# S5 stage: more gate bands computed before the batch loop, with the per-batch band schedule rebalanced to match

A Trainium2 kernel in raw Bass, reviewed for correctness before it was run.

## The reference

~~~python
import math
import jax
import jax.numpy as jnp
from jax import lax
import numpy as np
D_MODEL = 1024
BATCH = 1
SEQ = 128
DEPTH = 1
DEC_BATCH = 1
DEC_SEQ = 1024
PAST_LEN = 128
GRID_W = 64
GLA_HEADS = 4
GLA_KEY = D_MODEL // 2
GLA_VAL = D_MODEL
GLA_DK = GLA_KEY // GLA_HEADS
GLA_DV = GLA_VAL // GLA_HEADS
GATE_RANK = 16
GLA_TAU = 16.0
GLA_CHUNK = 64
S5_WIDTH = D_MODEL
S5_GROUP = 16
S5_GROUPS = S5_WIDTH // S5_GROUP
S5_STATE = 64
S5_CHUNK = 128
LRU_WIDTH = 3 * D_MODEL // 2
LRU_BLOCK = 128
LRU_BLOCKS = LRU_WIDTH // LRU_BLOCK
LRU_CONV = 4
LRU_C = 8.0
MLP_HIDDEN = 4 * D_MODEL
ALPHA = (2.0 * DEPTH) ** 0.25
BETA = (8.0 * DEPTH) ** -0.25
IN_WIDTHS = (GLA_KEY, GLA_KEY, GLA_VAL, GLA_VAL, 2 * GATE_RANK, S5_WIDTH, LRU_WIDTH, LRU_WIDTH, 3 * D_MODEL)
IN_COLS = sum(IN_WIDTHS)
kernel_name = "hybrid_gla_s5_rglru_flow_step"
F32 = jnp.float32
def _flip(z):
    return jnp.flip(z, axis=1)
def _in_splits():
    return tuple(int(i) for i in np.cumsum(IN_WIDTHS)[:-1])
def layer_norm(x, g, b, eps=1e-5):
    xf = x.astype(F32)
    mu = jnp.mean(xf, axis=-1, keepdims=True)
    var = jnp.mean(jnp.square(xf - mu), axis=-1, keepdims=True)
    y = (xf - mu) * lax.rsqrt(var + eps)
    return (y * g.astype(F32) + b.astype(F32)).astype(x.dtype)
def grid_pos_embed(n_tokens, dim):
    rows = n_tokens // GRID_W
    quarter = dim // 4
    omega = 1.0 / (10000.0 ** (jnp.arange(quarter, dtype=F32) / quarter))
    r = jnp.arange(rows, dtype=F32)[:, None, None] * omega
    cl = jnp.arange(GRID_W, dtype=F32)[None, :, None] * omega
    shape = (rows, GRID_W, quarter)
    emb = jnp.concatenate([jnp.broadcast_to(jnp.sin(r), shape), jnp.broadcast_to(jnp.cos(r), shape),
                           jnp.broadcast_to(jnp.sin(cl), shape), jnp.broadcast_to(jnp.cos(cl), shape)], axis=-1)
    return emb.reshape(rows * GRID_W, dim)
def gla_scan(q, k, v, log_a, s0):
    bsz, T, H, DK = q.shape
    DV = v.shape[-1]
    n = T // GLA_CHUNK
    def chunks(z):
        return z.reshape(bsz, n, GLA_CHUNK, H, z.shape[-1])
    q, k, v, log_a = chunks(q), chunks(k), chunks(v), chunks(log_a)
    cum = jnp.cumsum(log_a, axis=2)
    last = cum[:, :, -1:]
    q_dec = q * jnp.exp(cum)
    k_inv = k * jnp.exp(-cum)
    k_end = k * jnp.exp(last - cum)
    mask = jnp.tril(jnp.ones((GLA_CHUNK, GLA_CHUNK), dtype=bool))
    scores = jnp.where(mask, jnp.einsum("bnthk,bnshk->bnhts", q_dec, k_inv), 0.0)
    o_intra = jnp.einsum("bnhts,bnshv->bnthv", scores, v)
    upd = jnp.einsum("bnshk,bnshv->nbhkv", k_end, v)
    decay = jnp.exp(jnp.moveaxis(last[:, :, 0], 1, 0))
    def step(S, inp):
        d, u = inp
        return d[..., None] * S + u, S
    s_fin, s_start = lax.scan(step, s0, (decay, upd))
    o_inter = jnp.einsum("bnthk,nbhkv->bnthv", q_dec, s_start)
    return (o_intra + o_inter).reshape(bsz, T, H, DV), s_fin
def _complex_combine(e1, e2):
    a1r, a1i, b1r, b1i = e1
    a2r, a2i, b2r, b2i = e2
    return (a2r * a1r - a2i * a1i, a2r * a1i + a2i * a1r,
            a2r * b1r - a2i * b1i + b2r, a2r * b1i + a2i * b1r + b2i)
def _real_combine(e1, e2):
    return (e1[0] * e2[0], e2[0] * e1[1] + e2[1])
def s5_scan(u, lam_re, lam_im, log_step, b_re, b_im, c_re, c_im, s_re0, s_im0):
    bsz, T, G, I = u.shape
    n = T // S5_CHUNK
    step = jnp.exp(log_step)[:, None]
    mag = jnp.exp(lam_re * step)
    ang = lam_im * step
    ab_re, ab_im = mag * jnp.cos(ang), mag * jnp.sin(ang)
    den = jnp.square(lam_re) + jnp.square(lam_im)
    nr = ab_re - 1.0
    f_re = (nr * lam_re + ab_im * lam_im) / den
    f_im = (ab_im * lam_re - nr * lam_im) / den
    bb_re = f_re[..., None] * b_re - f_im[..., None] * b_im
    bb_im = f_re[..., None] * b_im + f_im[..., None] * b_re
    u_chunks = jnp.moveaxis(u.reshape(bsz, n, S5_CHUNK, G, I), 1, 0)
    def chunk_step(carry, u_c):
        s_re, s_im = carry
        x_re = jnp.einsum("bcgi,gpi->bcgp", u_c, bb_re)
        x_im = jnp.einsum("bcgi,gpi->bcgp", u_c, bb_im)
        x_re = x_re.at[:, 0].add(ab_re * s_re - ab_im * s_im)
        x_im = x_im.at[:, 0].add(ab_re * s_im + ab_im * s_re)
        a_re = jnp.broadcast_to(ab_re, x_re.shape)
        a_im = jnp.broadcast_to(ab_im, x_im.shape)
        _, _, h_re, h_im = lax.associative_scan(_complex_combine, (a_re, a_im, x_re, x_im), axis=1)
        y = jnp.einsum("bcgp,gip->bcgi", h_re, c_re) - jnp.einsum("bcgp,gip->bcgi", h_im, c_im)
        return (h_re[:, -1], h_im[:, -1]), y
    (s_re, s_im), ys = lax.scan(chunk_step, (s_re0, s_im0), u_chunks)
    return jnp.moveaxis(ys, 0, 1).reshape(bsz, T, G, I), s_re, s_im
def rglru_scan(x, gate_a, gate_i, lam, h0):
    log_a = -LRU_C * jax.nn.softplus(-lam) * jax.nn.sigmoid(gate_a)
    a = jnp.exp(log_a)
    b = jnp.sqrt(-jnp.expm1(2.0 * log_a)) * (jax.nn.sigmoid(gate_i) * x)
    b = b.at[:, 0].add(a[:, 0] * h0)
    _, h = lax.associative_scan(_real_combine, (a, b), axis=1)
    return h, h[:, -1]
def centred_depthwise_conv(x, w, bias):
    T = x.shape[1]
    left = LRU_CONV // 2
    right = LRU_CONV - 1 - left
    xp = jnp.pad(x, ((0, 0), (left, right), (0, 0)))
    return bias + sum(w[j] * xp[:, j:j + T] for j in range(LRU_CONV))
def mixer(h, lw, init):
    gla0, s5re0, s5im0, lru0 = [s.astype(F32) for s in init]
    bsz, T, _ = h.shape
    dt = h.dtype
    proj = h @ lw["w_in"]
    q, k, v, r, glr, u, lx, ly, gates = jnp.split(proj, _in_splits(), axis=-1)
    qh = q.astype(F32).reshape(bsz, T, GLA_HEADS, GLA_DK) * (GLA_DK ** -0.5)
    kh = k.astype(F32).reshape(bsz, T, GLA_HEADS, GLA_DK)
    vh = v.astype(F32).reshape(bsz, T, GLA_HEADS, GLA_DV)
    logits = jnp.einsum("bter,erk->btek", glr.astype(F32).reshape(bsz, T, 2, GATE_RANK),
                        lw["gla_w_gate"].astype(F32)) + lw["gla_b_gate"].astype(F32)
    log_a = (jax.nn.log_sigmoid(logits) / GLA_TAU).reshape(bsz, T, 2, GLA_HEADS, GLA_DK)
    o_f, sg_f = gla_scan(qh, kh, vh, log_a[:, :, 0], gla0[:, 0])
    o_b, sg_b = gla_scan(_flip(qh), _flip(kh), _flip(vh), _flip(log_a[:, :, 1]), gla0[:, 1])
    o = o_f + _flip(o_b)
    mu = jnp.mean(o, axis=-1, keepdims=True)
    var = jnp.mean(jnp.square(o - mu), axis=-1, keepdims=True)
    on = ((o - mu) * lax.rsqrt(var + 1e-5)).reshape(bsz, T, GLA_VAL)
    y_gla = (on * lw["gla_norm_g"].astype(F32) * jax.nn.silu(r.astype(F32))).astype(dt)
    uf = u.astype(F32)
    ug = uf.reshape(bsz, T, S5_GROUPS, S5_GROUP)
    s5p = [lw[nm].astype(F32) for nm in ("s5_b_re", "s5_b_im", "s5_c_re", "s5_c_im")]
    lam_re = lw["s5_lam_re"].astype(F32)
    lam_im = lw["s5_lam_im"].astype(F32)
    log_step = lw["s5_log_step"].astype(F32)
    ys_f, sr_f, si_f = s5_scan(ug, lam_re[0], lam_im[0], log_step[0], *s5p, s5re0[:, 0], s5im0[:, 0])
    ys_b, sr_b, si_b = s5_scan(_flip(ug), lam_re[1], lam_im[1], log_step[1], *s5p, s5re0[:, 1], s5im0[:, 1])
    ys = (ys_f + _flip(ys_b)).reshape(bsz, T, S5_WIDTH) + lw["s5_d"].astype(F32) * uf
    ys = jax.nn.gelu(ys).astype(dt)
    y_s5 = ys * jax.nn.sigmoid(ys @ lw["s5_w_glu"])
    xc = centred_depthwise_conv(lx, lw["lru_conv_w"], lw["lru_conv_b"]).astype(F32)
    xb = xc.reshape(bsz, T, LRU_BLOCKS, LRU_BLOCK)
    ga = jnp.einsum("btnc,encd->btend", xb, lw["lru_w_a"].astype(F32)).reshape(bsz, T, 2, LRU_WIDTH) \
        + lw["lru_b_a"].astype(F32)
    gi = jnp.einsum("btnc,encd->btend", xb, lw["lru_w_i"].astype(F32)).reshape(bsz, T, 2, LRU_WIDTH) \
        + lw["lru_b_i"].astype(F32)
    lam = lw["lru_lam"].astype(F32)
    hf, lf = rglru_scan(xc, ga[:, :, 0], gi[:, :, 0], lam[0], lru0[:, 0])
    hb, lb = rglru_scan(_flip(xc), _flip(ga[:, :, 1]), _flip(gi[:, :, 1]), lam[1], lru0[:, 1])
    y_lru = ((hf + _flip(hb)) * jax.nn.gelu(ly.astype(F32))).astype(dt)
    g_gla, g_s5, g_lru = jnp.split(jax.nn.sigmoid(gates), 3, axis=-1)
    merged = (g_gla * (y_gla @ lw["w_br_gla"]) + g_s5 * (y_s5 @ lw["w_br_s5"])
              + g_lru * (y_lru @ lw["w_br_lru"]))
    out = merged @ lw["w_out"]
    finals = (jnp.stack([sg_f, sg_b], axis=1), jnp.stack([sr_f, sr_b], axis=1),
              jnp.stack([si_f, si_b], axis=1), jnp.stack([lf, lb], axis=1))
    return out, finals
def trunk_layer(x, mod, lw, init):
    shift1, scale1, gate1, shift2, scale2, gate2 = jnp.split(mod[:, None, :], 6, axis=-1)
    mix, finals = mixer(x * (1 + scale1) + shift1, lw, init)
    x = layer_norm(ALPHA * x + gate1 * mix, lw["ln1_g"], lw["ln1_b"])
    hid = jnp.square(jax.nn.relu((x * (1 + scale2) + shift2) @ lw["w_mlp_in"]))
    x = layer_norm(ALPHA * x + gate2 * (hid @ lw["w_mlp_out"]), lw["ln2_g"], lw["ln2_b"])
    return x, finals
def setup_inputs(seed: int = 0) -> dict:
    key = jax.random.key(seed)
    ks = iter(jax.random.split(key, 64))
    L, D = DEPTH, D_MODEL
    def nrm(shape, scale):
        return scale * jax.random.normal(next(ks), shape, F32)
    def unif(shape, lo, hi):
        return jax.random.uniform(next(ks), shape, F32, lo, hi)
    lru_a8 = unif((L, 2, LRU_WIDTH), 0.9, 0.999)
    lru_s = lru_a8 ** (1.0 / LRU_C)
    inp = {}
    inp["x_prompt"] = nrm((BATCH, SEQ, D), 1.0)
    inp["x_sample"] = nrm((DEC_BATCH, DEC_SEQ, D), 1.0)
    inp["state_gla"] = nrm((DEC_BATCH, L, 2, GLA_HEADS, GLA_DK, GLA_DV), 1.0)
    inp["state_s5_re"] = nrm((DEC_BATCH, L, 2, S5_GROUPS, S5_STATE), 0.1)
    inp["state_s5_im"] = nrm((DEC_BATCH, L, 2, S5_GROUPS, S5_STATE), 0.1)
    inp["state_lru"] = nrm((DEC_BATCH, L, 2, LRU_WIDTH), 0.5)
    inp["c"] = nrm((DEC_BATCH, D), 1.0)
    inp["c_ctx"] = nrm((D,), 1.0)
    inp["w_ada"] = nrm((L, D, 6 * D), 0.5 * D ** -0.5)
    inp["b_ada"] = nrm((L, 6 * D), 0.02)
    inp["w_in"] = nrm((L, D, IN_COLS), D ** -0.5)
    inp["gla_w_gate"] = nrm((L, 2, GATE_RANK, GLA_KEY), GATE_RANK ** -0.5)
    inp["gla_b_gate"] = nrm((L, 2, GLA_KEY), 0.1)
    inp["gla_norm_g"] = 1.0 + nrm((L, GLA_VAL), 0.02)
    inp["s5_lam_re"] = -0.5 + nrm((L, 2, S5_GROUPS, S5_STATE), 0.01)
    inp["s5_lam_im"] = jnp.pi * jnp.arange(S5_STATE, dtype=F32) + nrm((L, 2, S5_GROUPS, S5_STATE), 0.01)
    inp["s5_log_step"] = unif((L, 2, S5_GROUPS), math.log(0.001), math.log(0.1))
    inp["s5_b_re"] = nrm((L, S5_GROUPS, S5_STATE, S5_GROUP), (2 * S5_GROUP) ** -0.5)
    inp["s5_b_im"] = nrm((L, S5_GROUPS, S5_STATE, S5_GROUP), (2 * S5_GROUP) ** -0.5)
    inp["s5_c_re"] = nrm((L, S5_GROUPS, S5_GROUP, S5_STATE), S5_STATE ** -0.5)
    inp["s5_c_im"] = nrm((L, S5_GROUPS, S5_GROUP, S5_STATE), S5_STATE ** -0.5)
    inp["s5_d"] = nrm((L, S5_WIDTH), 1.0)
    inp["s5_w_glu"] = nrm((L, S5_WIDTH, S5_WIDTH), S5_WIDTH ** -0.5)
    inp["lru_conv_w"] = nrm((L, LRU_CONV, LRU_WIDTH), LRU_CONV ** -0.5)
    inp["lru_conv_b"] = nrm((L, LRU_WIDTH), 0.02)
    inp["lru_w_a"] = nrm((L, 2, LRU_BLOCKS, LRU_BLOCK, LRU_BLOCK), LRU_BLOCK ** -0.5)
    inp["lru_b_a"] = nrm((L, 2, LRU_WIDTH), 0.1)
    inp["lru_w_i"] = nrm((L, 2, LRU_BLOCKS, LRU_BLOCK, LRU_BLOCK), LRU_BLOCK ** -0.5)
    inp["lru_b_i"] = nrm((L, 2, LRU_WIDTH), 0.1)
    inp["lru_lam"] = jnp.log(lru_s) - jnp.log1p(-lru_s)
    inp["w_br_gla"] = nrm((L, GLA_VAL, D), GLA_VAL ** -0.5)
    inp["w_br_s5"] = nrm((L, S5_WIDTH, D), S5_WIDTH ** -0.5)
    inp["w_br_lru"] = nrm((L, LRU_WIDTH, D), LRU_WIDTH ** -0.5)
    inp["w_out"] = nrm((L, D, D), BETA * D ** -0.5)
    inp["ln1_g"] = 1.0 + nrm((L, D), 0.02)
    inp["ln1_b"] = nrm((L, D), 0.02)
    inp["ln2_g"] = 1.0 + nrm((L, D), 0.02)
    inp["ln2_b"] = nrm((L, D), 0.02)
    inp["w_mlp_in"] = nrm((L, D, MLP_HIDDEN), D ** -0.5)
    inp["w_mlp_out"] = nrm((L, MLP_HIDDEN, D), BETA * MLP_HIDDEN ** -0.5)
    return inp
def reference(x_prompt, x_sample, state_gla, state_s5_re, state_s5_im, state_lru, c, c_ctx,
              w_ada, b_ada, w_in, gla_w_gate, gla_b_gate, gla_norm_g,
              s5_lam_re, s5_lam_im, s5_log_step, s5_b_re, s5_b_im, s5_c_re, s5_c_im, s5_d, s5_w_glu,
              lru_conv_w, lru_conv_b, lru_w_a, lru_b_a, lru_w_i, lru_b_i, lru_lam,
              w_br_gla, w_br_s5, w_br_lru, w_out, ln1_g, ln1_b, ln2_g, ln2_b, w_mlp_in, w_mlp_out):
    bp = x_prompt.shape[0]
    xp = x_prompt
    xs = x_sample + grid_pos_embed(x_sample.shape[1], D_MODEL).astype(x_sample.dtype)
    silu_ctx = jax.nn.silu(c_ctx)[None]
    silu_c = jax.nn.silu(c)
    zero_init = (jnp.zeros((bp, 2, GLA_HEADS, GLA_DK, GLA_DV), F32),
                 jnp.zeros((bp, 2, S5_GROUPS, S5_STATE), F32),
                 jnp.zeros((bp, 2, S5_GROUPS, S5_STATE), F32),
                 jnp.zeros((bp, 2, LRU_WIDTH), F32))
    fin_gla, fin_s5_re, fin_s5_im, fin_lru = [], [], [], []
    for l in range(DEPTH):
        lw = {"w_in": w_in[l], "gla_w_gate": gla_w_gate[l], "gla_b_gate": gla_b_gate[l],
              "gla_norm_g": gla_norm_g[l], "s5_lam_re": s5_lam_re[l], "s5_lam_im": s5_lam_im[l],
              "s5_log_step": s5_log_step[l], "s5_b_re": s5_b_re[l], "s5_b_im": s5_b_im[l],
              "s5_c_re": s5_c_re[l], "s5_c_im": s5_c_im[l], "s5_d": s5_d[l], "s5_w_glu": s5_w_glu[l],
              "lru_conv_w": lru_conv_w[l], "lru_conv_b": lru_conv_b[l], "lru_w_a": lru_w_a[l],
              "lru_b_a": lru_b_a[l], "lru_w_i": lru_w_i[l], "lru_b_i": lru_b_i[l], "lru_lam": lru_lam[l],
              "w_br_gla": w_br_gla[l], "w_br_s5": w_br_s5[l], "w_br_lru": w_br_lru[l], "w_out": w_out[l],
              "ln1_g": ln1_g[l], "ln1_b": ln1_b[l], "ln2_g": ln2_g[l], "ln2_b": ln2_b[l],
              "w_mlp_in": w_mlp_in[l], "w_mlp_out": w_mlp_out[l]}
        mod_ctx = silu_ctx @ w_ada[l] + b_ada[l]
        xp, fin = trunk_layer(xp, mod_ctx, lw, zero_init)
        fin_gla.append(fin[0])
        fin_s5_re.append(fin[1])
        fin_s5_im.append(fin[2])
        fin_lru.append(fin[3])
        mod_lat = silu_c @ w_ada[l] + b_ada[l]
        cache_l = (state_gla[:, l], state_s5_re[:, l], state_s5_im[:, l], state_lru[:, l])
        xs, _ = trunk_layer(xs, mod_lat, lw, cache_l)
    sdt = x_prompt.dtype
    new_state_gla = jnp.stack(fin_gla, axis=1).astype(sdt)
    new_state_s5_re = jnp.stack(fin_s5_re, axis=1).astype(sdt)
    new_state_s5_im = jnp.stack(fin_s5_im, axis=1).astype(sdt)
    new_state_lru = jnp.stack(fin_lru, axis=1).astype(sdt)
    return (xp, xs, new_state_gla, new_state_s5_re, new_state_s5_im, new_state_lru)
_drawn_inputs = setup_inputs
def setup_inputs(seed=0):
    import zlib
    import numpy as np
    out = dict(_drawn_inputs(seed))
    spreads = {}
    factors = {'state_gla': 8.0,
     'state_s5_re': 41.122,
     'state_s5_im': 42.036,
     'state_lru': 17.913,
     'gla_norm_g': 159.267,
     's5_lam_re': 80.13,
     's5_c_re': 38.1,
     's5_c_im': 37.474,
     's5_w_glu': 21.71,
     'lru_b_a': 3.789,
     'ln1_g': 7.841,
     'ln1_b': 7.992,
     'ln2_g': 7.175,
     'ln2_b': 19.53,
     's5_d': 4.206,
     'w_br_s5': 2.811}
    for name, (base, spread) in spreads.items():
        noise = np.random.default_rng([zlib.crc32(name.encode()), seed]).standard_normal(out[name].shape)
        drawn = base * np.exp(spread * noise) if base else spread * noise
        out[name] = jnp.asarray(drawn.astype(out[name].dtype))
    for name, factor in factors.items():
        out[name] = (out[name] * factor).astype(out[name].dtype)
    return out
~~~

## The kernel before

This version passed the check below.

Parts that the change does not touch are left out, as marked.

~~~python
from contextlib import ExitStack
import numpy as np
import concourse.bass as bass
from concourse import mybir
F32 = mybir.dt.float32
F32R = mybir.dt.float32r
I32 = mybir.dt.int32
ALU = mybir.AluOpType
ACT = mybir.ActivationFunctionType
P = 128
D = 1024
KD = D // P
TC = 128
TS = 1024
T = TC + TS
NB = 3
BW = T // NB
GRID_W = 64
ROWS = TS // GRID_W
ALPHA = 2.0 ** 0.25
LN_EPS = 1e-5
HEADS = 4
DK = 128
DV = 256
RANK = 16
GLA_TAU = 16.0
GCH = 64
NPAIR = T // P
LBLK = 12
CONV = 4
LRU_C = 8.0
NMOD1 = 2 * KD
NROW = KD - 1
LXW = T + 6
LXC = 2
LXS = TC + 5
XCW = LXW - CONV + 1
XCS = LXS - LXC
GROUPS = 64
S5P = 64
S5I = 16
SCH = 8
NCH = T // SCH
NCC = TC // SCH
NCS = TS // SCH
HID = 4 * D
HG = 4
NHG = HID // P // HG
UW = 1024
PROJ0 = 7
AHEAD = 3
AHEAD_BANK = (0, 1, 5, 6, 7, 2, 3, 4, 0)
GATE_BANK = (0, 1, 5)
AHEAD_UNITS = 5
U_AHEAD = 3
U_BANK = (0, 1, 2)
PAD_SLACK = 32
(PC_W, PC_B, PC_BA, PC_BI, PC_C, PC_H0, PC_NEG, PC_NEG2) = (0, 4, 5, 7, 9, 11, 13, 15)
NPC = 17
class Chain:
    def __init__(self, eng, sem, i=0, per=0):
        self.eng, self.sem, self.base, self.per, self.n = eng, sem, i * per, per, 0
    def mark(self, ins):
        ins.then_inc(self.sem, 1)
# ... lines 65 to 70 left out
    def end(self):
        assert self.n == self.per, (self.n, self.per)
def move(dve, out, in_):
    return dve.tensor_scalar(out, in_, 1.0, None, ALU.mult)
# ... lines 75 to 80 left out
class Early:
    COLS = 4 * T + HEADS * DK + 4 * HEADS + NPAIR + T // 2 + 2 * UW
    def __init__(self, nc, ctx):
        def sb(name, shape, dt=F32):
            return ctx.enter_context(nc.sbuf_tensor(name, shape, dt))
# ... lines 86 to 92 left out
class Core:
    def __init__(self, nc, ctx, dram):
        self.nc, self.ctx, self.dram = nc, ctx, dram
        self.zero = ctx.enter_context(nc.sbuf_tensor("zero", [P, 1], F32))[:, 0:1]
        self.psum = ctx.enter_context(nc.psum_tensor("bank", [P, 8 * 512], F32))
        self.bank = [self.psum[:, i * 512:(i + 1) * 512] for i in range(8)]
        self.stage, self.sems = 1, []
    def weight_buffers(self, ctx):
        self.raw, self.hi, self.lo = ([ctx.enter_context(self.nc.sbuf_tensor(f"w{self.stage}_{part}{s}", [P, UW], dt)) for s in range(2)]
                                      for part, dt in (("raw", F32), ("hi", F32R), ("lo", F32R)))
    def sem(self, name):
        self.sems.append(self.nc.alloc_semaphore(name=f"stage{self.stage}_{name}"))
# ... lines 105 to 168 left out
def modulate_and_lru(core, hhi, hlo, mod, lctx, gctx):
    nc, dram = core.nc, core.dram
    with ExitStack() as ctx:
        ctx.callback(core.end_stage)
        def sb(name, shape, dt=F32):
            return ctx.enter_context(nc.sbuf_tensor(name, shape, dt))
        def sem(name):
            return core.sem(name)
        NSR, NSC = 4, 5
        S = Stream(core, "lru")
        with ExitStack() as early:
            def tmp_sb(name, shape):
                return early.enter_context(nc.sbuf_tensor(name, shape, F32))
# ... lines 182 to 190 left out
        s5_lam = lctx.enter_context(nc.sbuf_tensor("lam", [P, 3, GROUPS], F32))
# ... lines 192 to 234 left out
        GN = 4 * NB
        NEXT = 2 * LBLK
        NCOL = NMOD1 - NROW
# ... lines 238 to 678 left out
def gla(core, hhi, hlo, pre, lam):
    nc, dram = core.nc, core.dram
    with ExitStack() as ctx:
        ctx.callback(core.end_stage)
        def sb(name, shape, dt=F32):
            return ctx.enter_context(nc.sbuf_tensor(name, shape, dt))
        def sem(name):
            return core.sem(name)
        S = Stream(core, "gla")
# ... lines 688 to 723 left out
        NSTEP = 2 * NPAIR
        STEPS = [(0, n) for n in range(NPAIR)] + [(1, 0)] + [(1, n) for n in range(NPAIR - 1, 0, -1)]
        PIECES = ((0, 1, 2), (0, 2, 1))
        LAST = HEADS - 1
        FREED_AT = {n: s for s, (d, n) in enumerate(STEPS) if d}
        VALUES = [list(range(NPAIR))] + [[0, 8, 7, 6, 5, 4, 1, 2, 3]] * LAST
        SILU = [(w, b) for w in range(2) for b in (2, 1, 0)]
        SILU_LAST = [(w, b) for b in (2, 1, 0) for w in range(2)]
        BEFORE = -1
        UNITS = [("glr", 0, 0), ("q", 0, 0), ("k", 0, 0), ("v", 0, 0), ("v", 0, 1)]
        SLOT = [0, 1, 0, 2, 1]
# ... lines 735 to 743 left out
        BANDS = [(u, b) for u, (kind, h, w) in enumerate(UNITS) if kind != "v"
                 for b in ((2, 1, 0) if kind == "r" else range(NB))]
        FIRST_BAND = {UNITS[u]: n for n, (u, b) in enumerate(BANDS) if n % NB == 0}
        PRE_BANDS = 3 * NB
# ... lines 748 to 787 left out
        PRE_GATES = [("gate", 0, 0, b) for b in range(NB)]
        PRE_ITEMS = [("value", 0, 0, 0), ("value", 0, 0, 1), ("value", 0, 0, 2), ("key", 0, 0, 0), ("value", 0, 0, 3),
                     ("key", 0, 0, 1), ("key", 0, 0, 2)]
        TAIL = [("var", LAST, 0, 1), ("var", LAST, 0, 2)]
        ITEM, FREED, AT_STEP = {}, [], {}
# ... lines 793 to 814 left out
        USED = {u: last_use(max(x for x in range(u) if SLOT[x] == SLOT[u])) for u in range(5, len(SLOT))}
# ... lines 816 to 1140 left out
                    dve.wait_ge(ec_done, 2 * h + d + 1)
                    ends = qd[d][:].rearrange("p (n x) -> p n x", x=P)[:, :, 0 if d else P - 1]
                    if d == 0:
                        st.mark(dve.tensor_copy(dec[d][:, ::NPAIR - 1], ends[:, ::NPAIR - 1]))
                        st.mark(dve.tensor_tensor(dec[d][:, 1:NPAIR - 1], ends[:, 1:NPAIR - 1], first[d][:, 2:NPAIR], ALU.mult))
                    else:
                        st.mark(dve.tensor_copy(dec[d][:, 0:2], ends[:, 0:2]))
                        st.mark(dve.tensor_tensor(dec[d][:, 2:NPAIR], ends[:, 2:NPAIR], first[d][:, 1:NPAIR - 1], ALU.mult))
                    st(dve.tensor_tensor(ki[d][:], k[:], ki[d][:], ALU.mult))
                    dve.sem_inc(k_free, 1)
                def ended(h, d, x):
                    m = NB * (2 * h + d) + x
                    if m >= 2:
                        g, y = divmod(m - 2, NB)
                        dve.wait_ge(item_mm, ITEM["key", g // 2, g % 2, y] + 1)
                    y = PIECES[d][x]
                    dve.tensor_tensor(kep[m % 2][:].rearrange("p (c t) -> p c t", t=P),
                                      ki[d][:, y * BW:(y + 1) * BW].rearrange("p (c t) -> p c t", t=P),
                                      dec[d][:, y * NB:(y + 1) * NB].unsqueeze(2).to_broadcast([P, NB, P]),
                                      ALU.mult).then_inc(ke_done, 1)
                def queries(h, d):
                    dve.wait_ge(band_free, FIRST_BAND["q", h, 0] + NB)
                    dve.tensor_tensor(qd[d][:], q[:], qd[d][:], ALU.mult).then_inc(gated, 1)
                def value(h, x):
                    key = ("value", h, 0, x)
                    n = VALUES[h][x]
                    src = item_bank(key)[:, 0:DV]
                    dve.wait_ge(item_mm, ITEM[key] + 1)
                    if h:
                        dve.wait_ge(o_mm, NSTEP * (h - 1) + FREED_AT[n] + 1)
                    st(dve.scalar_tensor_tensor(vt[:, n, :], src, -1.0, ones[:, 0:1].to_broadcast([P, DV]), ALU.mult, ALU.mult,
                                                accum_out=vmean[:, n:n + 1]))
                    if n == 0:
                        st(dve.tensor_copy(vctx[:], src))
                    dve.tensor_scalar(vt[:, n, :], src, vmean[:, n:n + 1], None, ALU.add).then_inc(free_dve, 1)
                def collect(h, s):
                    d, n = STEPS[s]
                    dve.wait_ge(o_mm, NSTEP * h + s + 1)
                    if d == 0 and n % NB == 0 and h >= 2:
                        dve.wait_ge(y_out[n // NB], 32 * (h - 1))
                    ov = o[h % 2][:, :, n * P:(n + 1) * P]
                    psum = out_psum(s).rearrange("p (v t) -> p v t", v=2)
                    if d == 0:
                        dve.tensor_copy(ov, psum).then_inc(o_done, 1)
                    else:
                        dve.tensor_tensor(ov, ov, psum, ALU.add).then_inc(o_done, 1)
                def advance(h, s):
                    g = NSTEP * h + s
                    d, n = STEPS[s]
                    dve.wait_ge(sc_mm, g + 1)
                    if g >= 2:
                        dve.wait_ge(o_mm, g - 1)
                    st.mark(dve.copy_predicated(probs[d][s % 2][:], keep[:, d, :], scores_psum(s)))
                    dst = end_state(s)
                    if n == 0:
                        if h:
                            dve.wait_ge(final_out[d], 16 * h)
                        st.mark(dve.tensor_copy(final[d][:], update_psum(s)))
                        dve.wait_ge(state_in, 32 * h + 32)
                        st(dve.scalar_tensor_tensor(dst[:], cached[d][:], -1.0, ones[:, 0:1].to_broadcast([P, DV]), ALU.mult,
                                                    ALU.mult, accum_out=cmean[d][:]))
                        at = NPAIR - 1 if d else 1
                        st(dve.tensor_scalar(dst[:], cached[d][:], cmean[d][:], first[d][:, at:at + 1], ALU.add, ALU.mult))
                    elif dst is not None:
                        st.mark(dve.scalar_tensor_tensor(dst[:], start_state(s)[:], dec[d][:, n:n + 1], update_psum(s),
                                                         ALU.mult, ALU.add))
                    st.sync()
                    dve.sem_inc(st_done, 1)
                    if n == 0:
                        dve.sem_inc(final_done, 1)
                def band_of(h, b):
                    y = norm_band(b)
                    return o[h % 2][:, :, y * BW:(y + 1) * BW]
                def spread(h, b):
                    dve.wait_ge(sq_done, NB * h + b + 1)
                    sq = osq[(NB * h + b) % 2]
                    dve.tensor_tensor(sq[:, 0], sq[:, 0], sq[:, 1], ALU.add).then_inc(vs_done, 1)
                def normalise(h, b):
                    dve.wait_ge(rs_done, NB * h + b + 1)
                    for w in range(2):
                        ov = band_of(h, b)[:, w]
                        st.mark(dve.scalar_tensor_tensor(ov, ov, params[:, h, 2 + w:3 + w], scale[:], ALU.mult, ALU.mult))
                    st.sync()
                    dve.sem_inc(gm_done, 1)
                def resonate(h, j):
                    w, b = (SILU if h < LAST else SILU_LAST)[j]
                    cols = slice(b * BW, (b + 1) * BW)
                    gain = (qd[0], ki[0])[w][:, cols] if h == LAST else rr[(2 * NB * h + j) % 2][:]
                    dve.wait_ge(band_free, FIRST_BAND["r", h, w] + NB - b)
                    ov = o[h % 2][:, w, cols]
                    dve.tensor_tensor(ov, ov, gain, ALU.mult).then_inc(rm_done, 1)
                dve.wait_ge(const_done, 6)
                keys(0, 0)
                ended(0, 0, 0)
                value(0, 0)
                ended(0, 0, 1)
                queries(0, 0)
                value(0, 1)
                value(0, 2)
                ended(0, 0, 2)
                value(0, 3)
                dve.wait_ge(small_in, 32)
                for h in range(HEADS):
                    for s in range(NSTEP):
                        advance(h, s)
                        if s:
                            collect(h, s - 1)
                        elif h:
                            collect(h - 1, NSTEP - 1)
                        for kind, hh, d, x in step_items(h, s):
                            if kind == "value":
                                value(hh, x)
                        if h and 1 <= s < 1 + NB:
                            spread(h - 1, s - 1)
                        if h and 3 <= s < 3 + NB:
                            normalise(h - 1, s - 3)
                        if h and 4 <= s < 4 + 2 * NB:
                            resonate(h - 1, s - 4)
                        if s == 3:
                            forget(h, 1)
                        if s == 4:
                            accumulate(h, 1)
                        if s == 6:
                            keys(h, 1)
                            ended(h, 1, 0)
                        if s == 7:
                            ended(h, 1, 1)
                            queries(h, 1)
                        if s == 8:
                            ended(h, 1, 2)
                        if h < LAST:
                            if s == 12:
                                forget(h + 1, 0)
                            if s == 13:
                                accumulate(h + 1, 0)
                            if s == 15:
                                keys(h + 1, 0)
                                ended(h + 1, 0, 0)
                            if s == 16:
                                ended(h + 1, 0, 1)
                                queries(h + 1, 0)
                            if s == 17:
                                ended(h + 1, 0, 2)
                        else:
                            if s in (14, 17):
                                spread(h, (s - 14) // 3)
                            if s == 16:
                                normalise(h, 0)
                            if s == 17:
                                resonate(h, 0)
                                resonate(h, 1)
                collect(LAST, NSTEP - 1)
                normalise(LAST, 1)
                spread(LAST, 2)
                resonate(LAST, 2)
                resonate(LAST, 3)
                normalise(LAST, 2)
                resonate(LAST, 4)
                resonate(LAST, 5)
G4 = 4
NBT = GROUPS // G4
LAGS = SCH + 1
KW = SCH * S5I
def s5_and_gates(core, hhi, hlo, lam):
    nc, dram = core.nc, core.dram
    with ExitStack() as ctx:
        ctx.callback(core.end_stage)
        def sb(name, shape, dt=F32):
            return ctx.enter_context(nc.sbuf_tensor(name, shape, dt))
        def sem(name):
            return core.sem(name)
        H1, H2 = slice(0, S5P), slice(S5P, P)
        UNITS_U, UNITS_G = KD, 3 * KD
        UNITS = UNITS_U + UNITS_G
        BANDS_U = NB * UNITS_U
        LEAD = 8
        HELD = 2
        LAST = NBT
        RESET = (NCC, NCS)
        S = Stream(core, "s5")
        S.raw, S.hi, S.lo = S.raw[::-1], S.hi[::-1], S.lo[::-1]
        pww = [sb(f"pww{c}", [P, GROUPS, SCH]) for c in "ri"]
        pq = [sb(f"pq{c}", [P, GROUPS, LAGS]) for c in "ri"]
        bb = [sb(f"bb{c}", [P, GROUPS, S5I]) for c in "ri"]
        cc = [sb(f"cc{c}", [P, GROUPS, S5I]) for c in "ri"]
        m8 = sb("m8", [P, GROUPS])
        inj = sb("inj", [P, 2, GROUPS])
        init = sb("s5_init", [P, 2, GROUPS])
        fins = sb("s5_fins", [P, 2, GROUPS])
        mask = sb("mask", [P, NCH])
        ident = sb("s5_ident", [P, P])
        gate = [sb(f"gate{s}", [P, T]) for s in range(2)]
        up = [g[:].rearrange("p (s c) -> p s c", s=SCH) for g in gate]
        with ExitStack() as early:
            def tmp_sb(name, shape):
                return early.enter_context(nc.sbuf_tensor(name, shape, F32))
            tmp_sb("lam_gap", [P, 3, GROUPS])
            sm = [tmp_sb(f"sm{n}", [P, GROUPS])[:] for n in range(8)]
            pw = [tmp_sb(f"pw{c}", [P, LAGS, GROUPS]) for c in "ri"]
            ptmp = [tmp_sb(f"ptmp{n}", [P, GROUPS, S5I]) for n in range(2)]
            cs = [tmp_sb(f"cs{n}", [P, 2, GROUPS]) for n in range(2)]
            sq = tmp_sb("phsq", [P, 2, GROUPS])
            blk = tmp_sb("blk", [P, P // S5I])
            blkt = tmp_sb("blkt", [P, P // S5I, S5I // 2])
            lagt = [tmp_sb(f"lagt{n}", [P, 4 * P]) for n in range(2)]
            lag0 = tmp_sb("lag0", [P, GROUPS * S5I // P, S5I])
            skip = tmp_sb("skip", [P, GROUPS * S5I // P, S5I])
            mul = tmp_sb("mul", [P, 8, 2, GROUPS])
            msw = tmp_sb("msw", [P, 8, 2, GROUPS])
            tabq = [tmp_sb(f"tabq{n}", [P, 2, 4 * G4, NCH]) for n in range(2)]
            tabt = tmp_sb("tabt", [P, 2, 4 * G4, NCC * 4])
        wt = [sb(f"wt{c}", [P, G4 * P]) for c in "ri"]
        wtmp = sb("wtmp", [P, G4 * P])
        win = sb("win", [P, 2 * G4, P])
        HN = NCH + 2
        def out_weights(s):
            return [sb(f"ca{s}{c}", [P, G4 * LAGS * S5I]) for c in "ri"]
        def input_buffer(s):
            return sb(f"ub{s}", [P, G4, NCH])
        def table_buffer(s):
            return sb(f"tab{s}", [P, 2, G4, NCH])
        ca = [out_weights(0)]
        bblk = [[sb(f"bblk{s}{c}", [P, G4, 2 * S5I]) for c in "ri"] for s in range(2)]
        catmp = sb("catmp", [P, G4 * LAGS * S5I])
        ca += [out_weights(1)]
        rt = [sb(f"rot{n}", [P, G4, NCH]) for n in range(2)]
        coef = sb("coef", [P, G4, NCH])
        sb("s5_pad", [P, 8])
        ub, tab = [input_buffer(0)], [table_buffer(0)]
        hn = [sb(f"hn{s}", [P, 2, G4, HN]) for s in range(2)]
        wias = [sb(f"wia{s}", [P, G4, P]) for s in range(2)]
        ub += [input_buffer(s) for s in (1, 2)]
        tab += [table_buffer(1)]
        yb = [sb(f"yb{s}", [P, G4, NCH]) for s in range(2)]
        kst = [sb(f"kst{s}", [32, G4, KW]) for s in range(2)]
        v = sb("s5v", [P, 2, G4, NCH])
        (p_in, act_p, trig, dve_s, pw_done, pq_done, bb_done, lag_mm, lag_done, lag_out, tab_done, tab_in0, tab_in1,
         band_done, band_free, item_done, item_free, w_done, w_free, wt_done, ca_done, pool_s, coef_done, bblk_done,
         scan_done, rot_done, fin_s, hn_done, kd_out, y_out0, y_out1, fin_out, const_done) = (
            sem(n) for n in (
                "p_in", "act_p", "trig", "dve_s", "pw_done", "pq_done", "bb_done", "lag_mm", "lag_done", "lag_out",
                "tab_done", "tab_in0", "tab_in1", "band_done", "band_free", "item_done", "item_free", "w_done", "w_free",
                "wt_done", "ca_done", "pool_s", "coef_done", "bblk_done", "scan_done", "rot_done", "fin_s", "hn_done",
                "kd_out", "y_out0", "y_out1", "fin_out", "const_done"))
        blk_clear = sem("blk_clear")
        tab_out = [sem(f"tab_out{s}") for s in range(2)]
        ub_in = [sem(f"ub_in{s}") for s in range(3)]
        wia_in = [sem(f"wia_in{s}") for s in range(2)]
        u_st = [sem(f"u_st{s}") for s in range(2)]
        gate_out = [sem(f"s5_gate_out{s}") for s in range(2)]
        tab_in, y_out = [tab_in0, tab_in1], [y_out0, y_out1]
        bank_r = core.psum[:, 4 * 512:6 * 512].rearrange("p (b x) -> p b x", b=2)
        bank_i = core.psum[:, 6 * 512:8 * 512].rearrange("p (b x) -> p b x", b=2)
        def w_view(bank):
            return bank[:, :, 0:2 * NCH].rearrange("p b (g c) -> p b g c", c=NCH)
        def two(ap):
            return ap.rearrange("p (b g) c -> p b g c", b=2)
        def v3(ap, a):
            return ap.rearrange("p (g a i) -> p g a i", g=G4, a=a)
        def bands(n, slot):
            per = [4 if k < 14 else 3 for k in range(LAST)] + [0]
            per[LAST] = NB * UNITS_G - LEAD - sum(per)
            first = BANDS_U + LEAD + sum(per[:n])
            cut = [first, first + 1, first + 2, first + 3, first + per[n]] if n < LAST else [first + per[n]] * 5
            if n == LAST:
                cut[0] = first
            return range(cut[slot], cut[slot + 1])
        T_ITEM, K_ITEM, Y_ITEM = [0], [], []
        count = 2
        for n in range(LAST + 1):
            if n + 1 < NBT:
                T_ITEM.append(count)
                count += 2
            if n < NBT:
                K_ITEM.append(count)
                count += 1
            if n:
                Y_ITEM.append(count)
                count += 2
        with nc.Block() as block:
            @block.sync
            def _(sync):
                S.prime(sync)
                sync.sem_inc(S.split_done, 2)
                sync.sem_inc(S.hi_done, 2)
                for par in range(2):
                    sync.sem_inc(S.raw_in[par], 16)
                sync.sem_inc(band_done, 3 + U_AHEAD)
                S.load(sync, 2, 0, dram["s5_units"][2])
                for e in range(2):
                    half = slice(e * S5P, (e + 1) * S5P)
                    for c in range(2):
                        sync.dma_start(bb[c][half], dram["s5_b"][c]).then_inc(p_in, 16)
                        sync.dma_start(cc[c][half], dram["s5_c"][c]).then_inc(p_in, 16)
                sync.dma_start(init[:], dram["s5_init"]).then_inc(p_in, 16)
                sync.dma_start(ident[:], dram["ident"]).then_inc(p_in, 16)
                sync.dma_start(skip[:], dram["s5_skip"]).then_inc(p_in, 16)
                def load_u(n):
                    sync.wait_ge(u_st[(n // 2) % 2], 16 * (n // 4 + 1))
                    for s in range(SCH):
                        src = dram["u_d"][n * G4 * S5I:(n + 1) * G4 * S5I].rearrange("(g j) s c -> j g s c", j=S5I)[:, :, s, :]
                        sync.dma_start(ub[n % 3][s * S5I:(s + 1) * S5I, :, :], src).then_inc(ub_in[n % 3], 16)
                def load_tab(n):
                    sync.wait_ge(tab_out[n // 4 % 2], 32 * (n // 8 + 1))
                    sync.dma_start(tab[n % 2][:], dram["s5_tab"][n]).then_inc(tab_in[n % 2], 16)
                def store_u(m):
                    sync.wait_ge(band_free, 3 * m + 3)
                    sync.dma_start(dram["u_d"][m * P:(m + 1) * P], up[m % 2]).then_inc(u_st[m % 2], 16)
                def store_tab(q):
                    sync.wait_ge(tab_done, q + 1)
                    dst = dram["s5_tab"][4 * q:4 * q + 4].rearrange("b p x g c -> p x b (g c)")
                    src = tabq[q % 2][:].rearrange("p x (b g) c -> p x b (g c)", b=4)
                    for x in range(2):
                        sync.dma_start(dst[:, x], src[:, x]).then_inc(tab_out[q % 2], 16)
                def load_unit(u):
                    S.load(sync, u, u % 2, dram["s5_units"][u])
                for m in range(2, UNITS_U - 1):
                    if m > 2:
                        load_unit(m)
                    store_u(m - 2)
                load_unit(UNITS_U - 1)
                store_tab(0)
                sync.wait_ge(lag_done, 1)
                sync.dma_start(dram["kd"].rearrange("(b g) j d i -> (g j) b d i", g=P // S5I)[:, :, SCH - 1, :],
                               lag0[:]).then_inc(lag_out, 16)
                store_u(UNITS_U - 3)
                load_unit(UNITS_U)
                store_u(UNITS_U - 2)
                load_unit(UNITS_U + 1)
                store_tab(1)
                load_unit(UNITS_U + 2)
                store_u(UNITS_U - 1)
                load_unit(UNITS_U + 3)
                store_tab(2)
                sync.wait_ge(tab_out[0], 64)
                load_u(0)
                load_tab(0)
                load_unit(UNITS_U + 4)
                store_tab(3)
                sync.wait_ge(tab_out[1], 64)
                sync.wait_ge(lag_out, 16)
                sync.sem_inc(const_done, 1)
                def units_from(n):
                    first = [b for s in range(4) for b in bands(n, s)]
                    return [b // NB + 2 for b in first if b % NB == 0 and b // NB + 2 < UNITS]
                for n in range(LAST + 1):
                    for u in units_from(n):
                        load_unit(u)
                    if n + 1 < NBT:
                        if n >= 2:
                            sync.wait_ge(item_done, Y_ITEM[n - 2] + 1 + 1)
                        load_u(n + 1)
                        if n >= 1:
                            sync.wait_ge(rot_done, n)
                        load_tab(n + 1)
                    if n < NBT:
                        sync.wait_ge(item_free, K_ITEM[n] + 1)
                        kd = dram["kd"][n * G4:(n + 1) * G4].rearrange("g j d i -> j g (d i)")
                        ks = kst[n % 2]
                        sync.dma_start(kd[:, :, SCH * S5I:(2 * SCH - 1) * S5I],
                                       ks[0:S5I, :, 0:(SCH - 1) * S5I]).then_inc(kd_out, 16)
                        sync.dma_start(kd[:, :, 0:(SCH - 1) * S5I],
                                       ks[S5I:2 * S5I, :, S5I:SCH * S5I]).then_inc(kd_out, 16)
                    if n:
                        sync.wait_ge(item_free, Y_ITEM[n - 1] + 1 + 1)
                        m = n - 1
                        for t in range(SCH):
                            dst = dram["y_d"][m * G4 * S5I:(m + 1) * G4 * S5I].rearrange("(g i) t c -> i g t c", i=S5I)[:, :, t, :]
                            sync.dma_start(dst, yb[m % 2][t * S5I:(t + 1) * S5I]).then_inc(y_out[m % 2], 16)
                    if n < NBT:
                        sync.wait_ge(kd_out, 32 * n + 32)
                        if n >= 2:
                            sync.wait_ge(item_done, Y_ITEM[n - 2] + 1 + 1)
                        for s in range(SCH):
                            d0 = (SCH - 1 - s) * S5I
                            sync.dma_start(wias[n % 2][s * S5I:(s + 1) * S5I], kd[:, :, d0:d0 + P]).then_inc(wia_in[n % 2], 16)
                sync.wait_ge(fin_s, 2 * NBT)
                sync.dma_start(dram["new_s5"], fins[:]).then_inc(fin_out, 16)
                sync.wait_ge(fin_out, 16)
                for s in range(2):
                    sync.wait_ge(y_out[s], 128 * (NBT // 2))
                    sync.wait_ge(gate_out[s], 16 * (UNITS_G // 2))
            @block.gpsimd
            def _(pool):
                st = Chain(pool, pool_s)
                def input_weights(n):
                    gs = slice(n * G4, (n + 1) * G4)
                    if n == 0:
                        pool.wait_ge(tab_done, 1)
                        pool.wait_ge(pq_done, 4)
                    else:
                        pool.wait_ge(item_done, T_ITEM[n - 1] + 1 + 1)
                    w4 = [v3(wt[c][:], SCH) for c in range(2)]
                    x4 = v3(wtmp[:], SCH)
                    wsb = [pww[c][:, gs, :].unsqueeze(3).to_broadcast([P, G4, SCH, S5I]) for c in range(2)]
                    bbb = [bb[c][:, gs, :].unsqueeze(2).to_broadcast([P, G4, SCH, S5I]) for c in range(2)]
                    st.mark(pool.tensor_tensor(w4[0], wsb[0], bbb[0], ALU.mult))
                    st(pool.tensor_tensor(x4, wsb[1], bbb[1], ALU.mult))
                    st(pool.tensor_tensor(w4[0], w4[0], x4, ALU.subtract))
                    st.mark(pool.tensor_tensor(w4[1], wsb[0], bbb[1], ALU.mult))
                    st(pool.tensor_tensor(x4, wsb[1], bbb[0], ALU.mult))
                    st(pool.tensor_tensor(w4[1], w4[1], x4, ALU.add))
                    pool.sem_inc(wt_done, 1)
                def splits(bs):
                    for b in bs:
                        if b % NB == NB - 1 and b // NB + 2 < UNITS:
                            S.split_lo(pool, b // NB + 2, b // NB % 2)
                st(pool.memset(mask[:], 1.0))
                st(pool.memset(mask[:, 0:1], 0.0))
                st(pool.memset(mask[H1, RESET[0]:RESET[0] + 1], 0.0))
                st(pool.memset(mask[H2, RESET[1]:RESET[1] + 1], 0.0))
                splits(range(BANDS_U))
                input_weights(0)
                splits(range(BANDS_U, BANDS_U + LEAD))
                for n in range(LAST + 1):
                    if n == 0:
                        input_weights(1)
                    splits(bands(n, 0))
                    splits(bands(n, 1))
                    if n + 2 < NBT:
                        input_weights(n + 2)
                    splits(bands(n, 2))
                    splits(bands(n, 3))
            @block.tensor
            def _(pe):
                def band(n):
                    u, b = divmod(n, NB)
                    par = u % 2
                    if b == 0:
                        pe.wait_ge(S.split_done, u + 3)
                    if n >= 2:
                        pe.wait_ge(band_free, n - 1)
                    out = core.bank[n % 2][:, 0:BW]
                    cols = slice(b * BW, (b + 1) * BW)
                    for k in range(KD):
                        w = slice(k * P, (k + 1) * P)
# ... lines 1577 to 1640 left out
                mm.then_inc(lag_mm, 1)
                for b in range(BANDS_U // 2, BANDS_U + LEAD - HELD):
                    band(b)
                pe.wait_ge(lag_done, 1)
                transposes(0)
                for b in range(BANDS_U + LEAD - HELD, BANDS_U + LEAD):
                    band(b)
                for n in range(LAST + 1):
# ... lines 1649 to 1665 left out
            def _(act):
# ... lines 1667 to 1756 left out
                for b in range(BANDS_U):
# ... lines 1758 to 1763 left out
                    if b in (9, 10):
                        output_powers(b - 9)
                for b in range(BANDS_U, BANDS_U + LEAD - HELD):
                    evac_gate(b)
                act.wait_ge(tab_done, 1)
# ... lines 1769 to 1771 left out
                b_blocks(0)
                for b in range(BANDS_U + LEAD - HELD, BANDS_U + LEAD):
                    evac_gate(b)
                act.wait_ge(tab_done, 4)
# ... lines 1776 to 1798 left out
            def _(dve):
                st = Chain(dve, dve_s)
                TT, TS_, STT = dve.tensor_tensor, dve.tensor_scalar, dve.scalar_tensor_tensor
                M, A_, SB = ALU.mult, ALU.add, ALU.subtract
# ... lines 1803 to 1807 left out
                ROUND = 1.5 * 2.0 ** 23
# ... lines 1809 to 1918 left out
                for q in range(4):
                    gs = slice(4 * G4 * q, 4 * G4 * (q + 1))
                    NG = 4 * G4
# ... lines 1922 to 2003 left out
def merge_and_mlp(core, mod, x1):
    nc, dram = core.nc, core.dram
    with ExitStack() as ctx:
        ctx.callback(core.end_stage)
        def sb(name, shape, dt=F32):
            return ctx.enter_context(nc.sbuf_tensor(name, shape, dt))
# ... lines 2010 to 2013 left out
        ORDER = [list(range(8)), [8, 9, 10, 11, 0, 1, 2, 3, 4, 5, 6, 7], [8, 9, 10, 11, 0, 1, 2, 3],
                 [4, 5, 6, 7, 8, 9, 10, 11], list(range(8))]
        USED = [0, 64, 160, 224, 288]
        FILL = [0, 8, 20, 28, 36]
        UNIT = [0, 8, 24, 32, 40]
        S = Stream(core, "mrg")
# ... lines 2020 to 2026 left out
        NLATE = 6 * KD - NMOD1
# ... lines 2028 to 2060 left out
        WHI = [S.hi[0][:], S.hi[1][:]] + [yhi[:, n, 0:UW] for n in (8, 9, 10, 11, 0, 1)]
        WLO = [S.lo[0][:], S.lo[1][:]] + [ylo[:, n, 0:UW] for n in (8, 9, 10, 11, 0, 1)]
        OUT_ORDER = [[4, 5, 0, 1, 2, 3, 6, 7], [6, 7, 0, 1, 2, 3, 4, 5], [4, 5, 0, 1, 6, 7, 2, 3]]
        U0 = UNIT[OUT]
        OUT_UNITS = [(4, 0), (5, 1), (0, 2), (1, 3), (2, 4), (3, 5), (6, 0), (7, 1), (4, 0), (5, 1), (6, 0), (7, 1)]
        M0 = U0 + len(OUT_UNITS)
        UG = 2 * HG
        END = M0 + UG * NHG
        SLOT = {U0 + n: slot for n, (_, slot) in enumerate(OUT_UNITS)}
# ... lines 2070 to 2072 left out
        VISITS = []
# ... lines 2074 to 2091 left out
        AT = {v[:4]: n for n, v in enumerate(VISITS)}
        FREED, EVAC, counts = [], {}, {"act": 0, "dve": 0, "in": 0}
        LAST_USE, HI_AFTER = {}, {}
# ... lines 2095 to 2109 left out
        TAIL = len(VISITS) - NB * KD
# ... lines 2111 to 2766 left out
def build(nc, dram):
    with ExitStack() as ctx:
        core = Core(nc, ctx, dram)
        mod = ctx.enter_context(nc.sbuf_tensor("mod", [P, 6 * KD, 2], F32))
        with ExitStack() as hctx:
            hhi = hctx.enter_context(nc.sbuf_tensor("hhi", [P, KD, T], F32R))
            hlo = hctx.enter_context(nc.sbuf_tensor("hlo", [P, KD, T], F32R))
# ... lines 2774 to 2779 left out
        x1 = ctx.enter_context(nc.sbuf_tensor("x1", [P, KD, T], F32))
# ... lines 2781 to 2866 left out
SCRATCH = {"gates": (3 * KD, P, T), "y_lru": (LBLK + 1, P, T), "y_gla": (KD + 2, P, T), "y_s5": (KD, P, T),
           "u_d": (D, SCH, NCH), "y_d": (D, SCH, NCH),
           "s5_tab": (NBT, P, 2, G4, NCH), "kd": (GROUPS, S5I, 2 * SCH - 1, S5I)}
OUTPUTS = {"new_lru": (P, 2, LBLK), "new_gla": (2 * HEADS, DK, DV), "new_s5": (P, 2, GROUPS), "y": (KD, P, T)}
def kernel(**inputs):
# ... lines 2872 to 2875 left out
    for name, a in layout(inputs).items():
        arrays[f"in_{name}"] = a
        dram[name] = nc.dram_tensor(f"in_{name}", a.shape, mybir.dt.from_np(a.dtype), kind="ExternalInput").ap()
    for name, shape in SCRATCH.items():
        dram[name] = nc.dram_tensor(f"mid_{name}", shape, F32, kind="Internal").ap()
    for name, shape in OUTPUTS.items():
        dram[name] = nc.dram_tensor(f"out_{name}", shape, F32, kind="ExternalOutput").ap()
# ... lines 2883 to 2890 left out
~~~

## The change

The S5 stage interleaves 72 gate-projection bands with 16 S5 batches, and some of those bands run ahead of the batch loop while the tables and lag kernels are being prepared. The change raises that lead from 8 bands to 16, so that TensorE has more independent work during the preparation. The batches then carry fewer bands: six batches take four and ten take three, and two bands are still left for the trip after the last batch.

~~~diff
--- before.py
+++ after.py
@@ -1312,9 +1312,9 @@
         H1, H2 = slice(0, S5P), slice(S5P, P)
         UNITS_U, UNITS_G = KD, 3 * KD
         UNITS = UNITS_U + UNITS_G
         BANDS_U = NB * UNITS_U
-        LEAD = 8
+        LEAD = 16
         HELD = 2
         LAST = NBT
         RESET = (NCC, NCS)
         S = Stream(core, "s5")
@@ -1397,9 +1397,9 @@
             return ap.rearrange("p (b g) c -> p b g c", b=2)
         def v3(ap, a):
             return ap.rearrange("p (g a i) -> p g a i", g=G4, a=a)
         def bands(n, slot):
-            per = [4 if k < 14 else 3 for k in range(LAST)] + [0]
+            per = [4 if k < 6 else 3 for k in range(LAST)] + [0]
             per[LAST] = NB * UNITS_G - LEAD - sum(per)
             first = BANDS_U + LEAD + sum(per[:n])
             cut = [first, first + 1, first + 2, first + 3, first + per[n]] if n < LAST else [first + per[n]] * 5
             if n == LAST:
~~~

## The check

The check is the build for the chip, then a run in the instruction-level simulator with its race detector on. The run must end, and the outputs must be finite and agree with the reference within bounds. The ways it can end:

A. it passes
B. a data race: two accesses to the same memory (SBUF, PSUM or DRAM) that nothing orders, a PSUM bank conflict among them
C. a semaphore race: a wait that different increments can meet, or an increment or clear that is not ordered with a wait and can change what the wait sees
D. deadlock or hang: instructions wait on each other for ever, whether the build finds the cycle, the simulator stops, or the run times out
E. NaN or inf turns up in an output or on the way
F. wrong values: finite, but they differ from the reference by more than the check allows
G. a read of memory that was never written or still holds another tile's data, or an access out of bounds
H. the build refuses the kernel: no space, an operand or instruction that the hardware rules do not allow, or a check of the builder such as low-precision accumulation
I. the chip stops the program with an error

## The review, before the run

**Band totals.** `UNITS_G` is 24 and `NB` is 3, so there are 72 gate bands. Before: 8 + (14·4 + 2·3) + 2 = 72. After: 16 + (6·4 + 10·3) + 2 = 72. `bands(n, slot)` still covers every band once. Each batch has at least three bands, so the `cut` list stays monotone. This is safe.

**Users of LEAD that follow it.** Pool's `splits(range(BANDS_U, BANDS_U + LEAD))` uses the symbol. So do the PE and ACT ranges ending at `BANDS_U + LEAD - HELD` and `BANDS_U + LEAD`. PE, ACT and Pool therefore agree that the lead is bands 24 to 39.

**Weight loads, the place that deserves the least trust.** The sync queue is shown in full. Its prologue loads units by hand, ending with `load_unit(UNITS_U)` to `load_unit(UNITS_U + 4)`, which are units 8 to 12. The rest come from `units_from(n)`, which yields `b // NB + 2` for each `b % NB == 0` among the bands of batch n.
- Before: the batch loop began at band 24 + 8 = 32. The first multiple of 3 is 33, giving unit 13. Prologue up to 12 and loop from 13 fit exactly, so sync loaded every unit.
- After: the loop begins at band 40. The first multiple of 3 is 42, giving unit 16. Bands 33, 36 and 39, which would name units 13, 14 and 15, now lie in the lead, where no `units_from` runs.
- The prologue was not extended. Units 13, 14 and 15 are never loaded. The earlier version needed no other loader, so none is hidden in the omitted lines.

**What the missing loads do.** The lead itself needs unit 13. Pool reaches `S.split_lo(pool, 13, 1)` at band 35, still before the batch loop. The body of `Stream` is not shown. The seeding `sync.sem_inc(S.raw_in[par], 16)` for units 0 and 1 shows that `raw_in` counts 16 per unit of each parity.
- Odd units 1 to 11 bring `raw_in[1]` to 96. Unit 13 needs 112.
- The hi/lo split of unit 13 therefore never starts, and `split_done` stops at the value for unit 12.
- PE band 39 is the first band of unit 13 and executes `pe.wait_ge(S.split_done, u + 3)`, a wait for 16. Unit 12 leaves the count at 15. PE halts there, or earlier if the engine making the hi part is stuck and stops feeding `band_free`.

**Could a later load rescue the count?** Sync's next load is unit 16, into the raw slot of parity 0. `S.load` receives the unit number and must wait until unit 14 has been split before it overwrites that slot. Unit 14 is itself unloaded and comes behind unit 13 in the split order. Sync waits for the split, the split waits for a load, and PE waits for both: a closed cycle. Unit 16 also has the wrong parity to raise `raw_in[1]`.

**Other suspicions.**
- Data race or PSUM conflict: the two-bank rotation in `band` is still guarded by `pe.wait_ge(band_free, n - 1)`. Nothing becomes less ordered.
- Stale weights: PE would read old `hi`/`lo` only if it passed the `split_done` wait, which it cannot.
- `gate` shares memory with `up`. The order of evacuations and the `u_st` / `gate_out` protocol keep their structure.
- SBUF space, shapes and dtypes: no tensor changes size.
- `T_ITEM`, `K_ITEM` and `Y_ITEM` do not depend on LEAD.
- Numerics: each band does the same arithmetic as before.

The Trainium skill's page on debugging hangs names an unsatisfiable semaphore wait as a main cause of kernel hangs, and that is the shape here. The remaining doubt is only that `Stream` is unseen.

Chances: A 2%, B 2%, C 2%, D 90%, E 1%, F 1%, G 1%, H 1%, I 0%.

Forecast: D.

## The result

The version deadlocked.

~~~text
DeadlockException: Deadlock detected!
simulate(): machine quiescent with 52 timeline(s) still parked — deadlock:
  core 0 I-10446: parked on SemWait { wait: SyncWait { sync_type: semaphore, id: 102, ant_name: Some("stage3_s5_hi_done"), wait_mode: sem_ge_imm, wait_value: Some(14), wait_reg: None }, receive_overhead_ns: 35 }
  core 0 I-10447: parked on DeviceAcquire { device: Engine { engine: Pool, component: WAIT_STAGE }, role: OTHER, parts: DeviceParts { mask: 65535, mode: 0 } }
  core 0 I-10448: parked on DeviceAcquire { device: Engine { engine: Pool, component: WAIT_STAGE }, role: OTHER, parts: DeviceParts { mask: 65535, mode: 0 } }
  core 0 I-10449: parked on DeviceAcquire { device: Engine { engine: Pool, component: WAIT_STAGE }, role: OTHER, parts: DeviceParts { mask: 65535, mode: 0 } }
  core 0 I-10451: parked on DeviceAcquire { device: Engine { engine: Pool, component: WAIT_STAGE }, role: OTHER, parts: DeviceParts { mask: 65535, mode: 0 } }
  core 0 I-10452: parked on DeviceAcquire { device: Engine { engine: Pool, component: WAIT_STAGE }, role: OTHER, parts: DeviceParts { mask: 65535, mode: 0 } }
  core 0 I-10453: parked on DeviceAcquire { device: Engine { engine: Pool, component: WAIT_STAGE }, role: OTHER, parts: DeviceParts { mask: 65535, mode: 0 } }
  core 0 I-10454: parked on DeviceAcquire { device: Engine { engine: Pool, component: WAIT_STAGE }, role: OTHER, parts: DeviceParts { mask: 65535, mode: 0 } }
  core 0 I-10456: parked on DeviceAcquire { device: Engine { engine: Pool, component: WAIT_STAGE }, role: OTHER, parts: DeviceParts { mask: 65535, mode: 0 } }
  core 0 I-10462: parked on DeviceAcquire { device: Engine { engine: Pool, component: ISSUE_QUEUE }, role: OTHER, parts: DeviceParts { mask: 65535, mode: 0 } }
  core 0 I-11638: parked on DeviceAcquire { device: Engine { engine: PE, component: WAIT_STAGE }, role: OTHER, parts: DeviceParts { mask: 65535, mode: 0 } }
  core 0 I-11638: parked on SemWait { wait: SyncWait { sync_type: semaphore, id: 121, ant_name: Some("stage3_band_free"), wait_mode: sem_ge_imm, wait_value: Some(37), wait_reg: None }, receive_overhead_ns: 29 }
  core 0 I-11639: parked on DeviceAcquire { device: Engine { engine: PE, component: WAIT_STAGE }, role: OTHER, parts: DeviceParts { mask: 65535, mode: 0 } }
  core 0 I-11640: parked on DeviceAcquire { device: Engine { engine: PE, component: WAIT_STAGE }, role: OTHER, parts: DeviceParts { mask: 65535, mode: 0 } }
  core 0 I-11641: parked on DeviceAcquire { device: Engine { engine: PE, component: 
~~~

## The repair

A later version passed the same check. Against the failing version:

~~~diff
--- before.py
+++ after.py
@@ -1470,19 +1470,22 @@
                 store_tab(1)
                 load_unit(UNITS_U + 2)
                 store_u(UNITS_U - 1)
                 load_unit(UNITS_U + 3)
                 store_tab(2)
                 sync.wait_ge(tab_out[0], 64)
                 load_u(0)
                 load_tab(0)
                 load_unit(UNITS_U + 4)
+                load_unit(UNITS_U + 5)
                 store_tab(3)
+                load_unit(UNITS_U + 6)
+                load_unit(UNITS_U + 7)
                 sync.wait_ge(tab_out[1], 64)
                 sync.wait_ge(lag_out, 16)
                 sync.sem_inc(const_done, 1)
                 def units_from(n):
                     first = [b for s in range(4) for b in bands(n, s)]
                     return [b // NB + 2 for b in first if b % NB == 0 and b // NB + 2 < UNITS]
                 for n in range(LAST + 1):
                     for u in units_from(n):
                         load_unit(u)
~~~

## Why

**The fault.** The change sets `LEAD = 16` and leaves alone the list of weight loads on the sync queue, which was sized for a lead of 8.

Gate units are loaded from two places. The prologue names them by hand and ends with `load_unit(UNITS_U + 4)`, which is unit 12. The batch loop takes the rest from `units_from(n)`, which returns `b // NB + 2` for each band of batch `n` with `b % NB == 0`.

- Lead of 8: the loop's bands start at 24 + 8 = 32. The first multiple of 3 is 33, giving unit 13, which follows unit 12 directly.
- Lead of 16: they start at 40. The first multiple of 3 is 42, giving unit 16. Bands 33, 36 and 39, which would give units 13, 14 and 15, are in the lead, where `units_from` is never asked.

No line of the printed sync queue loads units 13 to 15.

**How the message follows.** In code order, Pool runs `splits(range(BANDS_U, BANDS_U + LEAD))` before its batch loop. At band 35 the test `b % NB == NB - 1` holds, and it calls `S.split_lo(pool, 13, 1)`. The tool shows I-10446, listed directly ahead of instructions queued for Pool's wait stage, parked on `stage3_s5_hi_done` at `wait_value: Some(14)`. Sync adds 2 to that semaphore at the start, standing for units 0 and 1. At one increment per unit (the body of `Stream` is not printed), units 2 to 12 bring it to 13, so 14 is unit 13's own. The holder is the hi split of unit 13, which cannot run without the raw weights. The load that should precede it is in no queue. At the root this is a missing producer.

PE is parked on `stage3_band_free` at 37. `band(n)` waits with `pe.wait_ge(band_free, n - 1)`, so this is band 38, the last band of unit 12. Band 37 needed 36 and got through; the 37th release, band 36's if they come in order, is absent. That fits an engine that evacuates band 35, starts the hi split of unit 13 and stays there. The printed call `evac_gate(b)` suggests ScalarE, but the body of `evac_gate` is left out, so this step is inferred.

**The repair.** It adds `load_unit(UNITS_U + 5)`, `+ 6` and `+ 7`, which are units 13, 14 and 15: exactly the gap. All three matter. Unit 13 is split at band 35 and unit 14 at band 38, both in the lead. Unit 15 is split at band 41 in batch 0, and no loop trip loads it. The next unit from the loop is 16, so the sequence is whole again. No wait is removed or loosened, and the diff contains nothing else, so this cures the cause.

`LEAD = 16` and `4 if k < 6 else 3` stay in the passing version. The per-batch table is sound: 16 + 24 + 30 + 2 = 72 bands. The SBUF layout, the PSUM banks and the arithmetic play no part.

**Not settled.** The message is cut off before any entry for ScalarE, VectorE or sync. Where sync stopped is therefore not shown; its next weight load would be unit 16, in the first trip of the batch loop. The wait inside `S.load` is not printed either. Whether the new loads must stand exactly around `store_tab(3)` as they do is not run, and neither is a version with only some of them.

## On a chip

The same would happen on a chip: the hi split of unit 13 has no load to start it, so the wait for that split is not met, and the kernel would stop there until the runtime's timeout. This rests on the code and on the Trainium skill's page on debugging hangs, which lists unsatisfiable semaphore waits as a cause of kernel hangs; no chip run is shown.

## The review in hindsight

The review was right. The deciding step was listing the unit numbers produced by both loaders for the old and the new lead: "Prologue up to 12 and loop from 13 fit exactly", against "The first multiple of 3 is 42, giving unit 16". It also used the passing version as evidence that no third loader could be hidden in the omitted lines.

Its first-named stopping place for PE was the `split_done` wait of band 39. The run shows PE one band earlier, at band 38 on `band_free`. The review allowed for that with "or earlier if the engine making the hi part is stuck and stops feeding `band_free`", so this is a matter of detail. The Pool call at band 35 was placed correctly.

One small flaw is the phrase "a closed cycle". It rests on a wait inside `S.load` that is not printed. The fault is better described as a load that no queue issues.

## What to carry to other kernels

When a constant moves work from a loop into its prologue, find every list that was written out by hand for the old value, and check that prologue and loop together still produce each item exactly once. Here PE, ACT and Pool followed the symbol `LEAD`, while the sync queue's prologue loads of gate units were literal lines, and that engine fell out of step. Write down the last item of the prologue and the first of the loop, before and after the change: 12 and 13 became 12 and 16. A total that still adds up, such as 72 bands, says nothing of whether each band's inputs are loaded.
